# A change to a kernel

A Trainium2 kernel in raw Bass. Each change is traced through the code before it is run; then its result is given, and at the end why.

## The inputs

From the reference program:

~~~python
D_MODEL = 1024
BATCH = 1
SEQ = 256
DEPTH = 2
FOX_HEADS = 4
FOX_HEAD_DIM = 64
MOBA_HEADS = 4
MOBA_HEAD_DIM = 64
MOBA_BLOCK = 256
MOBA_TOPK = 3
MOBA_Q_CHUNK = 32
MLA_HEADS = 8
MLA_NOPE_DIM = 64
MLA_ROPE_DIM = 32
MLA_V_DIM = 64
MLA_Q_RANK = 256
MLA_KV_RANK = 128
ROPE_THETA = 10000.0
T5_BUCKETS = 32
T5_MAX_DISTANCE = 128
Q_BLOCK = 128
D_FF = -(-8 * D_MODEL // (3 * 256)) * 256
RMS_EPS = 1e-6
FOX_W = FOX_HEADS * FOX_HEAD_DIM
MOBA_W = MOBA_HEADS * MOBA_HEAD_DIM
MLA_W = MLA_HEADS * MLA_V_DIM
MIX_WIDTH = FOX_W + MOBA_W + MLA_W
IN_SIZES = (FOX_W, FOX_W, FOX_W, FOX_HEADS, MOBA_W, MOBA_W, MOBA_W, MLA_Q_RANK, MLA_KV_RANK, MLA_ROPE_DIM)
IN_WIDTH = 3 * FOX_W + FOX_HEADS + 3 * MOBA_W + MLA_Q_RANK + MLA_KV_RANK + MLA_ROPE_DIM
DEPTH_2 = 4
CHUNK = 64
N_MIXERS = 3
NORM_EPS = 1e-6
N_SUBLAYER_NORMS = 6
HG_EXPAND = 128
HG_HEADS = D_MODEL // HG_EXPAND
HG_F_DIM = HG_HEADS * HG_EXPAND
HG_V_DIM = D_MODEL // HG_HEADS
HG_BLOCK = 16
HG_MID = HG_BLOCK // 2
def setup_inputs(seed=0):
    out = dict(first_inputs(seed))
    for name, value in second_inputs(seed + 1).items():
        if name != "x":
            out[name + "_2"] = value
    return out
def setup_inputs(seed=0):
    import zlib
    import numpy as np
    out = dict(_drawn_inputs(seed))
    spreads = {}
    factors = {}
    for name, (base, spread) in spreads.items():
        noise = np.random.default_rng([zlib.crc32(name.encode()), seed]).standard_normal(out[name].shape)
        drawn = base * np.exp(spread * noise) if base else spread * noise
        out[name] = __import__('jax').numpy.asarray(drawn.astype(out[name].dtype))
    for name, factor in factors.items():
        out[name] = (out[name] * factor).astype(out[name].dtype)
    return out
~~~

## The kernel

This version passes the check below. Parts that the changes do not touch are left out, as marked.

~~~python
from contextlib import ExitStack, contextmanager
import numpy as np
import concourse.bass as bass
from concourse import mybir
F32 = mybir.dt.float32
F32R = mybir.dt.float32r
U32 = mybir.dt.uint32
ALU = mybir.AluOpType
ACT = mybir.ActivationFunctionType
AXX = mybir.AxisListType.X
P = 128
S = 256
NT = S // P
D = 1024
# ... lines 15 to 24 left out
HD = 64
IN_W = 1956
FOX_Q, FOX_K, FOX_V, MOBA_Q, MOBA_K, MOBA_V, C_Q, C_KV = 0, 256, 512, 772, 1028, 1284, 1540, 1796
ROPE = 32
# ... lines 29 to 47 left out
POOL_ORDER = (3, 2, 1, 0)
# ... lines 49 to 55 left out
def constants():
# ... lines 57 to 65 left out
    half = ROPE // 2
# ... lines 67 to 93 left out
class Steps:
# ... lines 95 to 99 left out
    def step(self, name, sem=None, by=1):
        sem = sem or self.own
        key = sem.name
        self.count[key] = self.count.get(key, 0) + by
        if name:
            self.table[name] = (sem, self.count[key], tuple(i for i, _, _ in self.loops))
        return by
    def alias(self, other, name):
        self.table[other] = self.table[name]
    def sem_of(self, name):
        return self.table[name][0] if name in self.table else self.own
    def at(self, name, back=0):
        if name not in self.table:
            return 1
        sem, value, where = self.table[name]
        mine = {i: reg for i, reg, _ in self.loops}
        for i in where:
            if i not in mine:
                value += (self.trips[i] - 1) * self.per.get((i, sem.name), 0)
        if back:
            value -= back * self.per.get((self.loops[-1][0], sem.name), 0)
        for i in where:
            if i in mine:
                value = mine[i] * self.per.get((i, sem.name), 0) + value
        return value
    def units(self, value, which, ring=None):
        for i, reg, units in self.loops:
# ... lines 127 to 134 left out
        before, r, n = dict(self.count), self.r, self.n
# ... lines 136 to 145 left out
def program(nc, A, out, table, per, trips):
    ctx = ExitStack()
    with ctx:
        def sb(name, shape, dt=F32):
            return ctx.enter_context(nc.sbuf_tensor(name, shape, dt))
        x = sb("x", [P, NT, D])
        xn = sb("xn", [P, NT, D])
        tmp = sb("tmp", [P, D])
# ... lines 154 to 163 left out
        stat = sb("stat", [P, 4, 8])
        half_power = sb("half_power", [P, 8])
        post = [sb(f"post{i}", [P, D]) for i in range(2)]
# ... lines 167 to 169 left out
        at = [0]
# ... lines 171 to 183 left out
        B = [ctx.enter_context(nc.psum_tensor(f"B{i}", [P, 512], F32)) for i in range(4)]
        Yt = ctx.enter_context(nc.psum_tensor("Y", [P, NT, D], F32))
        B += [Yt[:, i // 2, (i % 2) * 512:(i % 2) * 512 + 512] for i in range(4)]
        B = [b[:, :] for b in B]
        def sem(name):
            return ctx.enter_context(nc.semaphore(name))
        tensor_step, scalar_step = sem("tensor_step"), sem("scalar_step")
        vector_step, gpsimd_step = sem("vector_step"), sem("gpsimd_step")
# ... lines 192 to 203 left out
        t5_moved, t5_returned, output_stored = sem("t5_moved"), sem("t5_returned"), sem("output_stored")
# ... lines 205 to 231 left out
        t5_rows = [post[i][:, 0:2 * T5_W].rearrange("p (h j) -> p h j", h=2) for i in range(2)]
# ... lines 233 to 237 left out
        at[0] = 0
# ... lines 239 to 242 left out
        osq, hd = (tmp[:, i * 512:i * 512 + 512].rearrange("p (a b) -> p a b", a=2) for i in range(2))
# ... lines 244 to 255 left out
        at[0] = 0
# ... lines 257 to 270 left out
        at[0] = 0
# ... lines 272 to 277 left out
        rows_c, ident_c = tmp[:, 0:P], tmp[:, P:P + 8]
        bucket = tmp[:, 3 * P:3 * P + T5_W]
# ... lines 280 to 287 left out
        hgrn_units = [(g * D + c * CH) for c in range(4) for g in ((1, 0, 2, 3) if c else (2, 3, 1, 0))]
        def gains(p):
            if p[0] in "MF":
                a, b = {"M": (C_MIXA, C_MIXB), "F": (C_FFNA, C_FFNB)}[p[0]]
                return (lambda k: col[:, a + k:a + k + 1]), (lambda k: col[:, b + k:b + k + 1])
            c = C_SUB + (3 * int(p[0]) + "amb".index(p[1])) * KD
            return (lambda k: col[:, c + k:c + k + 1]), None
# ... lines 295 to 300 stand in the diff
            return p is not None and p[0] not in "MF" and p[1] in "ab"
        def turned_bank(p, t, k):
            if part_of(p) == 2:
                b = ((0, 1) if p in ("0m", "2m", "3m") else (2, 3)) + (4 + 2 * t, 5 + 2 * t)
                return B[b[k // 2]][:, (k % 2) * P:(k % 2) * P + P]
            return B[4 + 2 * t + k // 4][:, (k % 4) * P:(k % 4) * P + P]
        def part_of(p):
# ... lines 308 to 334 left out
        def _(sp):
            st = steps(sp, output_stored)
            def load(src, k=KD):
                slot = st.r % RING
                sp.wait_ge(unit_split, st.units(st.r + 1, 0))
                st.apart()
                n = src.shape[-1]
                sp.dma_start(shape3(raw[slot][:, 0:k * n], k) if k > 1 else raw[slot][:, 0:n], src)\
# ... lines 343 to 348 left out
            def scale_unit(i):
                c = 2 * ADA_W
                src = A["w_ada"][0][2 * i * P:2 * i * P + 2 * P, c:c + D].rearrange("(k p) n -> p k n", p=P)
                if i == 0:
                    sp.wait_ge(early_summed, len(EARLY_SUMMED) + 1)
                    sp.wait_ge(tensor_step, st.at("M0.direct"))
                sp.dma_start(shape3(scale_raw[i], 2), src).then_inc(scale_loaded[i], 16)
            def ffn(p, wgu, wdn):
                def jobs(place):
                    for n, (what, i) in enumerate(jobs_of(p).get(place, ()), job_number(p, place, 0) or 0):
                        slot = n % RING
                        if n >= RING:
                            sp.wait_ge(job_summed, n - RING + 1)
                        if n == 0 or p == "F1":
                            sp.wait_ge(vector_step, st.at(f"M{p[1]}.x1"))
                        if what in ("gate", "scale"):
                            layer, c = (int(p[1]), 2 * ADA_W + D) if what == "gate" else (1, 2 * ADA_W)
                            src = A["w_ada"][layer][2 * i * P:2 * i * P + 2 * P, c:c + D].rearrange("(k p) n -> p k n", p=P)
                            sp.dma_start(shape3(job_raw[slot], 2), src).then_inc(job_loaded[slot], 16)
                        else:
                            src = A["w_ada"][1][i * P:i * P + P, what * ADA_W:what * ADA_W + ADA_W]
                            sp.dma_start(job_raw[slot], src).then_inc(job_loaded[slot], 16)
# ... lines 371 to 401 left out
            def early_unit(k):
                i = k - EARLY_DIRECT
                sp.dma_start(early_raw[i], A["w_ada"][0][k * P:k * P + P, 0:ADA_W]).then_inc(early_loaded[i], 16)
# ... lines 405 to 408 left out
            for t in range(NT):
                sp.dma_start(x[:, t, :], A["x"][0, t * P:t * P + P, :]).then_inc(x_loaded, st.step("x.loaded", x_loaded, 16))
            for k in EARLY_SUMMED:
                early_unit(k)
            for l in range(LAYERS):
# ... lines 414 to 417 left out
                for e in MIX_LOADS[l]:
# ... lines 419 to 427 left out
                    if l == 0 and e == "v_f":
                        for dst, src in ((tri.rearrange("p a b -> p (a b)"), A["K_tri"]), (cs[:, 0].rearrange("p a b -> p (a b)"), A["K_cos"]),
                                         (cs[:, 1].rearrange("p a b -> p (a b)"), A["K_sin"]), (causal, A["K_causal"])):
                            sp.dma_start(dst, src).then_inc(tables_loaded, st.step("tables", tables_loaded, 16))
# ... lines 432 to 437 left out
            for i in range(4):
# ... lines 439 to 443 left out
                elif i == DIFF_LAYER:
                    for e in DIFF_UNITS:
                        load(cols(A["diff_w_in_2"][0], ("qkv".index(e[0]) * 4 + int(e[1])) * CH, CH))
                    out_rows(A["diff_w_out_2"][0])
                else:
                    for c in POOL_ORDER:
                        load(cols(A["pool_w_in_2"][0], c * CH, CH))
# ... lines 451 to 459 stand in the diff
            st = steps(pe, tensor_step, {unit_multiplied.name: RING})
            pe.sem_inc(unit_multiplied, RING)
            def mm3(o, lh, ll, rh, rl, first, last):
                pe.matmul(o, lh, rh, start=first, stop=False)
                pe.matmul(o, lh, rl, start=False, stop=False)
                return pe.matmul(o, ll, rh, start=False, stop=last)
            def unit(rounded=False):
# ... lines 467 to 474 left out
            def stationary(o, name, ready=None, kt=KD, halfway=None):
                hi, lo = unit()
                for c in range(2):
                    if halfway and c:
                        halfway()
                    for k in range(kt):
                        if ready and c == 0 and k % 4 == 0:
                            pe.wait_ge(vector_step, st.at(f"{ready}.h{NT - 1}.{k // 4}"))
                        s = slice(k * CH + c * P, k * CH + c * P + P)
                        mm = mm3(o[:, c * S:c * S + S], hi[:, s], lo[:, s], h_hi[:, k, :], h_lo[:, k, :],
                                 k == 0, k == kt - 1)
                mm.then_inc(unit_multiplied, st.step(name, unit_multiplied))
            def stationary_wide(banks, name, halfway=None):
                hi, lo = unit()
                for c in range(2):
                    if halfway and c:
                        halfway()
                    for k in range(KD):
                        s = slice(k * CH + c * P, k * CH + c * P + P)
# ... lines 494 to 496 left out
            def moving(os, name, n, lh, ll, kt, stride, halfway=None):
                hi, lo = unit()
                for t in range(NT):
                    if halfway and t:
                        halfway()
                    for c, (o, w) in enumerate(os[t]):
                        for k in range(kt):
                            s = slice(k * stride + c * 512, k * stride + c * 512 + w)
                            mm = mm3(o, lh[:, k, t * P:t * P + P], ll[:, k, t * P:t * P + P], hi[:, s], lo[:, s],
                                     k == 0, k == kt - 1)
                mm.then_inc(unit_multiplied, st.step(name, unit_multiplied))
            def into_y(name, lh, ll, first, last):
                hi, lo = unit()
                for t in range(NT):
                    mm = into_y_tile(t, hi, lo, lh, ll, first, last)
                mm.then_inc(unit_multiplied, st.step(name, unit_multiplied))
            def into_y_tile(t, hi, lo, lh, ll, first, last, follower=None, halfway=None):
                for k in range(2):
                    if halfway and k:
                        halfway()
                    for c in range(2):
                        if follower and k == 1 and c == 0:
                            turned_input(follower, 0, 0)
                        s = slice(k * D + c * 512, k * D + c * 512 + 512)
# ... lines 521 to 526 stand in the diff
                    turned_input(follower, 0, 1)
            def into_y_pair(p, names, parts, first, last, before, between=0):
                units = []
                for t in range(NT):
                    for i, (lh, ll) in enumerate(parts):
                        if t == 0:
                            units.append(unit())
# ... lines 534 to 540 stand in the diff
                        mm.then_inc(tensor_step, st.step(f"{p}.y0"))
                if last:
                    st.alias(f"{p}.y1", names[1])
            def turned_input(p, t, g):
                pe.wait_ge(vector_step, st.at(f"{input_of[p]}.x{t}.{g}"))
                for k in range(4 * g, 4 * g + 4):
                    mm = pe.transpose(turned_bank(p, t, k), x[:, t, k * P:k * P + P], ident[:, :])
                    if k % 2:
# ... lines 549 to 554 left out
            def first_pair_folded(p, works):
# ... lines 556 to 561 left out
                pe.wait_ge(vector_step, st.at(f"{p}.lead.half"))
# ... lines 563 to 578 left out
            def first_pair(p, works, turned=False):
# ... lines 580 to 587 left out
                elif turned:
                    units = [unit(True)]
                    split = st.units(st.r + RING, 0)
                    pe.wait_ge(vector_step, st.at(f"{p}.lead.half"))
# ... lines 592 to 596 left out
                else:
# ... lines 598 to 600 left out
                    for i, (work, name) in enumerate(works):
# ... lines 602 to 605 left out
                for i, (work, name) in enumerate(works):
                    work(units[i], 1, p if i == 0 else None)\
                        .then_inc(unit_multiplied, st.step(name, unit_multiplied))
            def by_tokens(o, n):
                def work(w, t, ready, part=None, ks=range(KD)):
                    hi, lo = w
                    out = o[:, t * n:t * n + n]
                    for k in ks:
                        if ready and k % part_of(ready) == 0:
                            pe.wait_ge(vector_step, st.at(f"{ready}.h{t}.{k // part_of(ready)}"))
                        s, rows_of = slice(k * n, k * n + n), slice(t * P, t * P + P)
# ... lines 617 to 621 left out
                        else:
                            mm = mm3(out, h_hi[:, k, rows_of], h_lo[:, k, rows_of], hi[:, s], lo[:, s], k == 0, k == KD - 1)
                    return mm
                return work
            def stationary_half(o, w, c, name=None):
                hi, lo = w
                for k in range(KD):
                    s = slice(k * CH + c * P, k * CH + c * P + P)
                    mm = mm3(o[:, c * S:c * S + S], hi[:, s], lo[:, s], h_hi[:, k, :], h_lo[:, k, :], k == 0, k == KD - 1)
                if name:
                    mm.then_inc(unit_multiplied, st.step(name, unit_multiplied))
            def moving_half(o, w, t, name=None):
                hi, lo = w
                for k in range(KD):
                    s = slice(k * CH, k * CH + CH)
                    mm = mm3(o[:, t * CH:t * CH + CH], h_hi[:, k, t * P:t * P + P], h_lo[:, k, t * P:t * P + P],
# ... lines 638 to 640 left out
            def ffn(p, after=lambda c: None):
# ... lines 642 to 659 left out
                def last_inputs(t, i):
                    if t == 0:
                        pe.wait_ge(vector_step, st.at(f"{p}.{(names[-1], 'last')[i]}.act"))
                (first_pair_folded if folded(p) else first_pair)\
                    (p, ((by_tokens(B[0], CH), f"{p}.first.gate"), (by_tokens(B[1], CH), f"{p}.first.up")))
                if folded(p):
                    def halfway():
                        pe.wait_ge(scalar_step, st.at(f"{p}.first.silu"))
                        spread_inverse(p, B[2])
                    stationary_wide(GATE_BANKS, f"{p}.second.gate", halfway)
                else:
                    pe.wait_ge(scalar_step, st.at(f"{p}.first.silu"))
                    stationary(B[0], f"{p}.second.gate")
                pe.wait_ge(vector_step, st.at(f"{p}.first.mul"))
# ... lines 674 to 677 left out
                mm.then_inc(tensor_step, st.step(f"{p}.first.turned"))
# ... lines 679 to 699 left out
            def mixer1(l):
                p = f"M{l}"
                first = st.r
# ... lines 703 to 705 left out
                def at(e):
                    st.r = first + MIX_LOADS[l].index(e)
# ... lines 708 to 806 left out
                def dense(s):
# ... lines 808 to 830 left out
                    elif s == 11:
# ... lines 832 to 834 left out
                        pe.wait_ge(st.sem_of(f"{p}.acc1"), st.at(f"{p}.acc1"))
# ... lines 836 to 857 left out
                pe.wait_ge(vector_step, st.at(f"{p}.post"))
                out_unit(units["out0"], 0, 1).then_inc(unit_multiplied, st.step(f"{p}.out0", unit_multiplied))
# ... lines 860 to 878 left out
            def hgrn(p):
                def stationary_unit(u, e, c):
                    if c:
                        pe.wait_ge(st.sem_of(f"{p}.{e}{c - 1}.ev"), st.at(f"{p}.{e}{c - 1}.ev"))
                    stationary(B[u], f"{p}.{e}{c}")
                def moving_unit(u, e, c, halfway=None):
                    if c:
                        pe.wait_ge(st.sem_of(f"{p}.{e}{c - 1}.ev"), st.at(f"{p}.{e}{c - 1}.ev"))
                    moving([[(B[u][:, t * CH:t * CH + CH], CH)] for t in range(NT)], f"{p}.{e}{c}", CH, h_hi, h_lo, KD, CH, halfway)
                def scores(c):
                    bi, bx, bs = (0, 2, 3) if c == 3 else (4, 6, 7)
                    pe.wait_ge(vector_step, st.at(f"{p}.qk{c}"))
                    if c == 3:
                        for e in "qfvg":
                            pe.wait_ge(st.sem_of(f"{p}.{e}3.ev"), st.at(f"{p}.{e}3.ev"))
# ... lines 894 to 909 left out
                    for i in range(4):
                        h, t = divmod(i, NT)
                        half = slice(i * P // 2, i * P // 2 + P // 2)
# ... lines 913 to 977 left out
            def diff(p):
                units = {}
                def half(e, c):
                    b = B[{"q2": 1, "q3": 1, "q1": 1, "q0": 2, "k1": 2, "k2": 2, "k3": 2}.get(e, 0)]
                    if c == 0:
# ... lines 983 to 985 left out
                        if before:
                            pe.wait_ge(st.sem_of(f"{p}.{before}.ev"), st.at(f"{p}.{before}.ev"))
# ... lines 988 to 1032 left out
                def out_tile(u, t, halfway=None):
# ... lines 1034 to 1041 left out
                    follower = next_of[p] if t == 1 and u == 3 else None
# ... lines 1043 to 1045 left out
                    elif u == 3:
                        mm.then_inc(tensor_step, st.step(f"{p}.y0"))
# ... lines 1048 to 1077 left out
            def pooling(p):
                first, second, third, fourth = POOL_ORDER
# ... lines 1080 to 1086 left out
                first_pair_folded(p, ((by_tokens(B[first], CH), f"{p}.p{first}"), (by_tokens(B[second], CH), f"{p}.p{second}")))
# ... lines 1088 to 1090 left out
                for g in (first, second, third):
# ... lines 1092 to 1094 left out
                for g in POOL_ORDER:
# ... lines 1096 to 1098 left out
                    for c in range(2):
                        for k in range(2):
                            s = slice((2 * g + k) * CH + c * P, (2 * g + k) * CH + c * P + P)
                            parts = pooled_parts(g)
                            mm = mm3(B[g][:, c * S:c * S + S], hi[:, s], lo[:, s], parts[0][:, k, :], parts[1][:, k, :], k == 0, k == 1)
# ... lines 1104 to 1119 left out
            def columns(name, n, b, src):
                pe.wait_ge(st.sem_of(f"{name}.loaded"), st.at(f"{name}.loaded"))
# ... lines 1122 to 1145 left out
            def between_chunks(c):
# ... lines 1147 to 1156 left out
                elif c == 8:
                    pe.wait_ge(vector_step, st.at("F0.post"))
# ... lines 1159 to 1171 left out
            pe.wait_ge(vector_step, st.at("F1.post"))
# ... lines 1173 to 1177 left out
        def _(act):
# ... lines 1179 to 1181 left out
                act.wait_ge(unit_multiplied, st.units(st.n + 1, 1))
                act.activation(w_hi[st.n % RING][:, 0:n], raw[st.r % RING][:, 0:n], ACT.Copy).then_inc(unit_rounded, 1)
                st.r += 1
                st.n += 1
            def copy(out, in_, scale=1.0):
                return act.activation(out, in_, ACT.Copy, scale=scale)
            def square(name, i, src):
                st.apart()
# ... lines 1190 to 1195 stand in the diff
                    hi(lead)
                    to_h(p, 0)
                    act.wait_ge(st.sem_of(f"{post}.y1"), st.at(f"{post}.y1"))
                    square(f"{post}.psq1", 5, Yt[:, 1, :])
                    act.wait_ge(vector_step, st.at(f"{prev}0.1"))
                    square(f"{p}.sq0", 0, x[:, 0, :])
                    hi(lead)
                    to_h(p, 1)
                    act.wait_ge(vector_step, st.at(f"{prev}1.1"))
                    square(f"{p}.sq1", 1, x[:, 1, :])
                    return
                for t in range(NT):
                    if post:
                        act.wait_ge(st.sem_of(f"{post}.y{t}"), st.at(f"{post}.y{t}"))
                        square(f"{post}.psq{t}", 4 + t, Yt[:, t, :])
                    if lead and t == 0:
                        hi(lead)
                    if p and (t == 0 or not post):
                        act.wait_ge(vector_step, st.at(f"{prev}{t}"))
                        square(f"{p}.sq{t}", t, x[:, t, :])
                if p:
                    to_h(p, 0)
                    if post:
                        act.wait_ge(vector_step, st.at(f"{prev}1"))
                        square(f"{p}.sq1", 1, x[:, 1, :])
# ... lines 1221 to 1223 left out
            def by_token(out, bank):
                for t in range(NT):
                    mm = act.activation(out[:, t, :], bank[:, t * CH:t * CH + CH], ACT.Identity, scale=stat[:, 2, t:t + 1])
# ... lines 1227 to 1230 left out
            def to_h(p, t, a=None, b=None):
                a, b = gains(p) if a is None else (a, b)
# ... lines 1233 to 1241 left out
            def ffn(p, lead, after=lambda c: None):
# ... lines 1243 to 1246 left out
                def body(tag, prev, before=True):
# ... lines 1248 to 1251 left out
                    if folded(p) and before:
                        move_low(p, tag, "gate", GATE_BANKS)
                        act.wait_ge(vector_step, st.at(f"{p}.{tag}.scaled"))
                        act.activation(tmp[:, 0:2 * S], gate_scaled, ACT.Silu).then_inc(scalar_step, st.step(f"{p}.{tag}.silu"))
                    elif folded(p):
                        act.wait_ge(gpsimd_step, st.at(f"{p}.rs"))
                        for t in range(NT):
                            mm = act.activation(tmp[:, t * S:t * S + S], B[0][:, t * S:t * S + S], ACT.Silu, scale=stat[:, 2, t:t + 1])
                        mm.then_inc(scalar_step, st.step(f"{p}.{tag}.silu"))
                    else:
                        act.activation(tmp[:, 0:2 * S], B[0], ACT.Silu).then_inc(scalar_step, st.step(f"{p}.{tag}.silu"))
# ... lines 1263 to 1274 left out
                    act.activation(a_hi[:, 0:2, :].rearrange("p a b -> p (a b)"), tmp[:, 2 * S:4 * S] if before else B[6], ACT.Copy)\
                        .then_inc(scalar_step, st.step(f"{p}.{tag}.ahi"))
                body("first", None, False)
                body("second", "first")
                after(1)
                if jobs_of(p):
                    prev = "second"
                    for c, tag in enumerate(chunks_of(p), 2):
# ... lines 1283 to 1289 left out
                act.wait_ge(unit_multiplied, st.at(f"{p}.last.gate"))
                if folded(p):
                    act.wait_ge(vector_step, st.at(f"{p}.last.scaled"))
                act.activation(tmp[:, 0:2 * S], gate_scaled if folded(p) else B[0], ACT.Silu).then_inc(scalar_step, st.step(f"{p}.last.silu"))
                hi(2 * D)
                act.wait_ge(vector_step, st.at(f"{p}.last.mul"))
                act.activation(h_hi[:, 0:2, :], shape3(tmp[:, 2 * S:4 * S], 2), ACT.Copy)\
                    .then_inc(scalar_step, st.step(f"{p}.last.ahi"))
# ... lines 1298 to 1306 left out
            def mixer1(l):
                p = f"M{l}"
                first = st.r - 2
# ... lines 1310 to 1376 left out
                def group_squares(kind, last):
                    n, a, b = GROUPS[kind]
                    act.wait_ge(vector_step, st.at(f"{p}.ob{last}"))
# ... lines 1380 to 1498 left out
            def diff(p):
# ... lines 1500 to 1518 left out
                def squares(u):
# ... lines 1520 to 1523 left out
                    act.activation(tmp[:, 0:2 * S], B[3], ACT.Square).then_inc(scalar_step, st.step(f"{p}.osq{u}"))
# ... lines 1525 to 1559 left out
            def pooling(p):
# ... lines 1561 to 1566 left out
                first, second, third, fourth = POOL_ORDER
# ... lines 1568 to 1581 left out
                for g in POOL_ORDER:
                    act.wait_ge(st.sem_of(f"{p}o.tr{g}"), st.at(f"{p}o.tr{g}"))
# ... lines 1584 to 1599 left out
            for t in range(NT):
                square(f"M0.sq{t}", t, x[:, t, :])
            for t in range(NT):
                act.wait_ge(gpsimd_step, st.at(f"M0.rs{t}"))
                act.activation(xn[:, t, :], x[:, t, :], ACT.Identity, scale=stat[:, 2, t:t + 1]).then_inc(scalar_step, st.step(f"M0.xn{t}"))
# ... lines 1605 to 1637 left out
            for s, p in enumerate(names):
# ... lines 1639 to 1647 left out
        def _(dve):
# ... lines 1649 to 1654 left out
            def lo_first(p, n):
                dve.wait_ge(unit_rounded, st.units(st.n + 1, 1))
                lo_part(0, n // 2).then_inc(vector_step, st.step(f"{p}.lead.half"))
# ... lines 1658 to 1668 left out
            def ts(o, i, a, b, op0=ALU.mult, op1=ALU.add):
                return dve.tensor_scalar(o, i, a, b, op0, op1) if b is not None else \
# ... lines 1671 to 1675 left out
            def pre(p, t):
                dve.wait_ge(gpsimd_step, st.at(f"{p}.rs{t}"))
                for g in range(2):
                    ts(xn[:, t, g * 512:g * 512 + 512], x[:, t, g * 512:g * 512 + 512], stat[:, 2, t:t + 1], None)\
                        .then_inc(vector_step, st.step(f"{p}.xn{t}.{g}"))
            def boundary(done, p, n=0, factor=1.0, lead=0):
                def post_norm(t):
                    dve.wait_ge(gpsimd_step, st.at(f"{done}.prs{t}"))
                    dve.wait_ge(st.sem_of(f"{done}.post"), st.at(f"{done}.post"))
                    if t:
                        dve.wait_ge(vector_step, st.at(f"{done}.x0"))
                    dve.scalar_tensor_tensor(tmp[:, :], Yt[:, t, :], stat[:, 2, 4 + t:5 + t], post[n][:, :],
                                             ALU.mult, ALU.mult)
# ... lines 1689 to 1694 stand in the diff
                    if t:
                        dve.wait_ge(vector_step, st.at(f"{done}.x0"))
                    for g in range(2):
                        s = slice(g * 512, g * 512 + 512)
                        dve.scalar_tensor_tensor(tmp[:, s], Yt[:, t, s], stat[:, 2, 4 + t:5 + t], post[n][:, s],
                                                 ALU.mult, ALU.mult)
                        dve.drain()
# ... lines 1702 to 1707 stand in the diff
                    lo_first(p, lead)
                    post_norm_halves(1)
                    to_h(p, 1)
                    lo_second(lead)
                    return
                post_norm(0)
                if modulated(p):
                    lo_first(p, lead)
                    pre(p, 0)
                    post_norm(1)
# ... lines 1718 to 1724 left out
                post_norm(1)
                if p:
                    dve.wait_ge(vector_step, st.at(f"{done}.x1"))
# ... lines 1728 to 1731 left out
            def to_h(p, t, a=None, b=None):
                a, b = gains(p) if a is None else (a, b)
                for g in range(KD // part_of(p)):
                    to_h_part(p, t, g, a, b)
            def to_h_part(p, t, g, a=None, b=None):
                    a, b = gains(p) if a is None else (a, b)
# ... lines 1738 to 1742 left out
                    elif b:
                        for k in range(n * g, n * g + n):
                            ts(tmp[:, k * P:k * P + P], part(k), a(k), b(k))
                        dve.drain()
                    for k in range(n * g, n * g + n):
# ... lines 1748 to 1750 left out
                        elif b:
                            i = dve.tensor_tensor(o, tmp[:, k * P:k * P + P], h, ALU.subtract)
# ... lines 1753 to 1755 left out
            def ffn(p, lead, after=lambda c: None):
                def jobs(place):
                    for n, (what, i) in enumerate(jobs_of(p).get(place, ()), job_number(p, place, 0) or 0):
# ... lines 1759 to 1779 left out
                def join(tag, which, banks):
                    dve.wait_ge(scalar_step, st.at(f"{p}.{tag}.{which}_low"))
                    for c in range(2):
                        s = slice(c * S, c * S + S)
# ... lines 1784 to 1796 left out
                def body(tag, prev, before=True, c=0):
# ... lines 1798 to 1808 left out
                    tt(tmp[:, 2 * S:4 * S], tmp[:, 0:2 * S], gate_scaled if wide(p, tag) else B[1], ALU.mult)\
# ... lines 1810 to 1834 left out
                dve.wait_ge(scalar_step, st.at(f"{p}.last.silu"))
                dve.wait_ge(unit_multiplied, st.at(f"{p}.last.up"))
                tt(tmp[:, 2 * S:4 * S], tmp[:, 0:2 * S], B[1], ALU.mult)\
                    .then_inc(vector_step, st.step(f"{p}.last.mul"))
                dve.wait_ge(scalar_step, st.at(f"{p}.last.ahi"))
                tt(h_lo[:, 0:2, :], shape3(tmp[:, 2 * S:4 * S], 2), h_hi[:, 0:2, :].bitcast(F32), ALU.subtract)\
                    .then_inc(vector_step, st.step(f"{p}.last.act"))
# ... lines 1842 to 1903 left out
            def gate_gain(p, g, rows, gains):
                dve.wait_ge(tensor_step, st.at(rows))
                dve.wait_ge(st.sem_of(gains), st.at(gains))
                for c in range(2):
                    tt(g[:, c * 512:c * 512 + 512], g[:, c * 512:c * 512 + 512], B[(6, 7)[c] if p[0] == "M" else (2, 3)[c]], ALU.mult)\
                        .then_inc(vector_step, st.step(f"{p}.post"))
            def mixer1(l):
                p = f"M{l}"
                first = st.r - 2
                def at(e):
                    st.r = first + MIX_LOADS[l].index(e)
# ... lines 1915 to 1941 left out
                for t in range(NT):
                    ts(lat[:, t, 0:CH], lat[:, t, 0:CH], stat[:, 2, 2 * t:2 * t + 1], None)
                    ts(lat[:, t, CH:CH + P], lat[:, t, CH:CH + P], stat[:, 2, 2 * t + 1:2 * t + 2], None).then_inc(vector_step, st.step(f"{p}.latn{t}"))
# ... lines 1945 to 1999 left out
                def normed(kind):
                    n, a, b = GROUPS[kind]
                    dve.wait_ge(gpsimd_step, st.at(f"{p}.ors.{kind}"))
                    for t in range(NT):
                        ts(osb[:, t, a:b], osb[:, t, a:b], stat[:, 2, 3 * t + n:3 * t + n + 1], None).then_inc(vector_step, st.step(f"{p}.on.{kind}"))
# ... lines 2005 to 2065 left out
            def hgrn(p):
# ... lines 2067 to 2070 left out
                def forget(c):
# ... lines 2072 to 2076 left out
                    tt(hf, shape3(B[0], 2), spread(hgrn_row, slice(0, P)), ALU.mult).then_inc(vector_step, st.step(f"{p}.f{c}.ev"))
# ... lines 2078 to 2106 left out
                def products(c):
                    i = c % 2
                    dve.wait_ge(unit_multiplied, st.at(f"{p}.q{c}"))
                    tt(hq, shape3(B[1], 2), spread(hgrn_row, slice(0, P)), ALU.mult).then_inc(vector_step, st.step(f"{p}.q{c}.ev"))
# ... lines 2111 to 2199 left out
            def diff(p):
# ... lines 2201 to 2215 left out
                def move_queries(u):
                    dve.wait_ge(unit_multiplied, st.at(f"{p}.q{u}"))
                    dve.scalar_tensor_tensor(dq[:, 2 * u:2 * u + 2, :], shape3(B[2 if u == 0 else 1], 2), HD ** -0.5,
                                             spread(diff_row, slice(0, P)), ALU.mult, ALU.mult).then_inc(vector_step, st.step(f"{p}.q{u}.ev"))
# ... lines 2220 to 2292 left out
            def pooling(p):
# ... lines 2294 to 2305 left out
                first, second, third, fourth = POOL_ORDER
                for _ in range(3):
                    lo(KD * CH)
                to_group(first)
# ... lines 2310 to 2313 left out
                to_out(first)
# ... lines 2315 to 2368 left out
            def between_chunks(c):
                if c == 3:
                    lower_bounds_in()
                elif c == 5:
                    lower_bounds()
                    gate_gain("F0", post[1], "F0.rows2", "F0.gain")
# ... lines 2375 to 2377 left out
            def gate_of_last(c):
                if c == 7:
                    gate_gain("F1", post[1], "F1.rows2", "F1.gain")
# ... lines 2381 to 2388 left out
            for s, p in enumerate(names):
# ... lines 2390 to 2396 left out
        def _(pool):
            st = steps(pool, gpsimd_step)
            def rms(name, after, i0, i1, n, i2=1):
                pool.wait_ge(scalar_step, st.at(after))
                st.apart()
                a = slice(i0, i1, i2)
                pool.tensor_scalar(stat[:, 1, a], stat[:, 0, a], 1.0 / n, EPS, ALU.mult, ALU.add).then_inc(gpsimd_step, st.step(f"{name}.ms"))
                pool.wait_ge(gpsimd_step, st.at(f"{name}.ms"))
                st.apart()
# ... lines 2406 to 2411 stand in the diff
                    .then_inc(gpsimd_step, st.step(f"{post}.prs{t}.ms"))
                pool.wait_ge(gpsimd_step, st.at(f"{post}.prs{t}.ms"))
                pool.tensor_tensor(stat[:, 2, i:i + 1], stat[:, 1, i:i + 1], half_power[:, 0:1], ALU.pow)\
                    .then_inc(gpsimd_step, st.step(f"{post}.prs{t}"))
            def unshifted(p, t):
                _, b = gains(p)
                for g in range(4):
# ... lines 2419 to 2423 left out
            def boundary(post, p):
                for t in range(NT):
                    if folded(post):
                        folded_rms(post, t)
                    elif post:
                        rms(f"{post}.prs{t}", f"{post}.psq{t}", 4 + t, 5 + t, D)
# ... lines 2430 to 2435 left out
                if unscaled(p):
                    rms(f"{p}.rs", f"{p}.sq1", 0, 2, D)
                    pool.wait_ge(gpsimd_step, st.at(f"{p}.rs"))
                    for t in range(NT):
                        d = pool.tensor_scalar(inverse_diagonal[:, t * P:t * P + P], ident[:, :], stat[:, 2, t:t + 1], 0.0, ALU.mult, ALU.add)
                    d.then_inc(gpsimd_step, st.step(f"{p}.diagonal"))
                    pool.tensor_scalar(stat[:, 3, 0:2], stat[:, 1, 0:2], EPS, 0.0, ALU.mult, ALU.add).then_inc(gpsimd_step, st.step(f"{p}.eps"))
# ... lines 2443 to 2455 left out
            def group_norm(p, kind):
                n, a, b = GROUPS[kind]
                both = slice(n, n + 4, 3)
                pool.wait_ge(scalar_step, st.at(f"{p}.osq.{kind}1"))
                st.apart()
                pool.tensor_scalar(stat[:, 1, both], stat[:, 0, both], 1.0 / (b - a), EPS, ALU.mult, ALU.add)\
# ... lines 2462 to 2464 left out
                pool.tensor_tensor(stat[:, 2, both], stat[:, 1, both], half_power[:, 0:2], ALU.pow)\
                    .then_inc(gpsimd_step, st.step(f"{p}.ors.{kind}"))
            def mixer1(l):
                p = f"M{l}"
                for n, i0, w in (("q", 0, CH), ("k", 1, P)):
                    pool.wait_ge(scalar_step, st.at(f"{p}.sqk1"))
                    st.apart()
                    pool.tensor_scalar(stat[:, 1, i0:4:2], stat[:, 0, i0:4:2], 1.0 / w, EPS, ALU.mult, ALU.add).then_inc(gpsimd_step, st.step(f"{p}.lms{n}"))
                pool.wait_ge(gpsimd_step, st.at(f"{p}.lmsk"))
                st.apart()
                pool.tensor_tensor(stat[:, 2, 0:4], stat[:, 1, 0:4], half_power[:, 0:4], ALU.pow).then_inc(gpsimd_step, st.step(f"{p}.rsl"))
# ... lines 2476 to 2494 left out
                for e in ("uq.ev", "uq.ev1"):
                    pool.wait_ge(st.sem_of(f"{p}.{e}"), st.at(f"{p}.{e}"))
                    st.apart()
                half = ROPE // 2
                for tag, v, heads in (("q", qlat, MLA_H), ("k", None, 1)):
                    if v is None:
                        x1 = lat[:, :, 384:384 + half]
                        x2 = lat[:, :, 384 + half:384 + ROPE]
                        o1, o2 = krot[:, :, 0:half], krot[:, :, half:ROPE]
                        c_, s_ = cs[:, 0], cs[:, 1]
                        r = [m_[:, 0:NT * half].rearrange("p (t d) -> p t d", t=NT) for m_ in rot]
                    else:
                        x1, x2 = v[:, :, :, HD:HD + half], v[:, :, :, HD + half:]
                        o1, o2 = x1, x2
                        c_, s_ = (cs[:, i].unsqueeze(2).to_broadcast([P, NT, heads, half]) for i in range(2))
                        r = [m_.rearrange("p (t h d) -> p t h d", t=NT, h=heads) for m_ in rot]
                    for i, (a, b) in enumerate(((x1, c_), (x2, s_), (x2, c_), (x1, s_))):
# ... lines 2512 to 2562 left out
            def constants_for(i):
                pool.wait_ge(vector_step, st.at("F1.x1" if i == 0 else f"{i - 1}m.x1"))
# ... lines 2565 to 2593 left out
            pool.memset(ones[:, :], 1.0).then_inc(gpsimd_step, st.step("half"))
# ... lines 2595 to 2597 left out
            pool.wait_ge(gpsimd_step, st.at("half"))
# ... lines 2599 to 2623 left out
            pool.memset(tmp[:, :], 0.0).then_inc(gpsimd_step, st.step("M0.zero_scale"))
            pool.wait_ge(gpsimd_step, st.at("M0.zero_scale"))
            pool.dma_start(tmp[0:1, :], A["b_ada"][0:1, 2 * ADA_W:2 * ADA_W + D]).then_inc(scale_bias_loaded, 16)
# ... lines 2627 to 2634 left out
            pool.wait_ge(vector_step, st.at("M0.x1"))
# ... lines 2636 to 2654 left out
            pool.wait_ge(vector_step, st.at("F0.x1"))
# ... lines 2656 to 2658 left out
            def post_gain(s):
                i, j = divmod(s, 3)
                if s >= 2:
                    pool.wait_ge(vector_step, st.at(f"{names[s - 2]}.x1"))
                pool.dma_start(post[s % 2][:, :], A["norm_gains_2"][i, 2 * j + 1:2 * j + 2, :].to_broadcast([P, D]))\
                    .then_inc(post_gain_loaded[s % 2], st.step(f"{names[s]}.post", post_gain_loaded[s % 2], 16))
            pool.wait_ge(vector_step, st.at("M1.x1"))
            post_gain(0)
            boundary("F1", names[0])
            pool.wait_ge(vector_step, st.at("F1.x1"))
# ... lines 2669 to 2696 left out
~~~

## The check

Each version is built for the chip and then run in the instruction-level simulator with its race detector on. The run must end, and the outputs must be finite and agree with the reference within bounds. A version can fail by a data race, a semaphore race, a deadlock, NaN or inf, wrong values, a read of memory that it has not written, or a refusal by the build. The simulator fills memory that was never written with NaN and refuses most reads of bytes that still belong to an earlier tile.

## Change 1, to the kernel above

~~~diff
--- before.py
+++ after.py
@@ -295,6 +295,7 @@
         def hgrn_bank(t, g):
             return 2 * t if g else 4 + 2 * t
         names = [f"{i}{c}" for i in range(4) for c in "amb"]
+        names_of_all = names
         input_of = dict(zip(names, ["F1"] + names))
         next_of = {p: n for n, p in input_of.items()}
         def folded(p):
@@ -451,9 +452,12 @@
                     load(A["pool_w_group_2"][0].rearrange("g (k p) n -> p (g k) n", p=P))
                     out_rows(A["pool_w_out_2"][0], POOL_ORDER)
                 ffn(f"{i}b", A["ffn2_w_in_2"][i], A["ffn2_w_out_2"][i])
-            for t in range(NT):
-                sp.wait_ge(vector_step, st.at(f"3b.x{t}"))
-                sp.dma_start(out[0, t * P:t * P + P, :], x[:, t, :]).then_inc(output_stored, st.step(f"out{t}", output_stored, 16))
+            sp.wait_ge(vector_step, st.at("3b.x0"))
+            sp.dma_start(out[0, 0:P, :], x[:, 0, :]).then_inc(output_stored, st.step("out0", output_stored, 16))
+            for g in range(2):
+                s = slice(g * 512, g * 512 + 512)
+                sp.wait_ge(vector_step, st.at(f"3b.x1.{g}"))
+                sp.dma_start(out[0, P:2 * P, s], x[:, 1, s]).then_inc(output_stored, st.step("out1", output_stored, 16))
             sp.wait_ge(output_stored, st.at("out1"))
         @block.tensor
         def _(pe):
@@ -521,6 +525,14 @@
                         mm = mm3(B[4 + 2 * t + c], lh[:, k, t * P:t * P + P], ll[:, k, t * P:t * P + P],
                                  hi[:, s], lo[:, s], first and k == 0, last and k == 1)
                 return mm
+            def into_y_tile_by_columns(p, hi, lo, lh, ll):
+                for c in range(2):
+                    for k in range(2):
+                        s = slice(k * D + c * 512, k * D + c * 512 + 512)
+                        mm = mm3(B[6 + c], lh[:, k, P:2 * P], ll[:, k, P:2 * P], hi[:, s], lo[:, s], False, k == 1)
+                    if c == 0:
+                        mm.then_inc(tensor_step, st.step(f"{p}.y1.half"))
+                return mm
             def finish_pair(mm, name, follower):
                 mm.then_inc(unit_multiplied, st.step(name, unit_multiplied))
                 if follower:
@@ -534,7 +546,10 @@
                             st.r += between if i == 0 else 0
                         before(t, i)
                         follower = next_of.get(p) if last and t == 1 and i == 1 and unscaled(next_of.get(p)) else None
-                        mm = into_y_tile(t, *units[i], lh, ll, first and i == 0, last and i == 1, follower)
+                        if p == names_of_all[-1] and t == 1 and i == 1:
+                            mm = into_y_tile_by_columns(p, *units[i], lh, ll)
+                        else:
+                            mm = into_y_tile(t, *units[i], lh, ll, first and i == 0, last and i == 1, follower)
                         if t:
                             finish_pair(mm, names[i], follower)
                     if last and t == 0:
@@ -1190,6 +1205,14 @@
                 act.drain()
                 act.activation(junk[:, 0:src.shape[-1]], src, ACT.Square, accum_out=stat[:, 0, i:i + 1]).then_inc(scalar_step, st.step(name))
             def boundary(post, p, prev=None, lead=0):
+                if p is None:
+                    act.wait_ge(tensor_step, st.at(f"{post}.y0"))
+                    square(f"{post}.psq0", 4, Yt[:, 0, :])
+                    act.wait_ge(tensor_step, st.at(f"{post}.y1.half"))
+                    square(f"{post}.psq1.0", 6, Yt[:, 1, 0:512])
+                    act.wait_ge(st.sem_of(f"{post}.y1"), st.at(f"{post}.y1"))
+                    square(f"{post}.psq1", 5, Yt[:, 1, 512:D])
+                    return
                 if unscaled(p):
                     act.wait_ge(st.sem_of(f"{post}.y0"), st.at(f"{post}.y0"))
                     square(f"{post}.psq0", 4, Yt[:, 0, :])
@@ -1689,6 +1712,19 @@
                     dve.drain()
                     dve.scalar_tensor_tensor(x[:, t, :], tmp[:, :], factor, x[:, t, :], ALU.mult, ALU.add)\
                         .then_inc(vector_step, st.step(f"{done}.x{t}"))
+                def last_tile():
+                    halves = [slice(g * 512, g * 512 + 512) for g in range(2)]
+                    dve.wait_ge(vector_step, st.at(f"{done}.x0"))
+                    for g, y in enumerate((f"{done}.y1.half", f"{done}.y1")):
+                        dve.wait_ge(st.sem_of(y), st.at(y))
+                        dve.scalar_tensor_tensor(tmp[:, halves[g]], Yt[:, 1, halves[g]], factor, post[n][:, halves[g]],
+                                                 ALU.mult, ALU.mult).then_inc(vector_step, st.step(f"{done}.weighted{g}"))
+                    dve.wait_ge(gpsimd_step, st.at(f"{done}.prs1"))
+                    for g in range(2):
+                        dve.wait_ge(vector_step, st.at(f"{done}.weighted{g}"))
+                        dve.scalar_tensor_tensor(x[:, 1, halves[g]], tmp[:, halves[g]], stat[:, 2, 5:6], x[:, 1, halves[g]],
+                                                 ALU.mult, ALU.add).then_inc(vector_step, st.step(f"{done}.x1.{g}"))
+                    st.alias(f"{done}.x1", f"{done}.x1.1")
                 def post_norm_halves(t):
                     dve.wait_ge(gpsimd_step, st.at(f"{done}.prs{t}"))
                     dve.wait_ge(st.sem_of(f"{done}.post"), st.at(f"{done}.post"))
@@ -1702,6 +1738,10 @@
                         dve.scalar_tensor_tensor(x[:, t, s], tmp[:, s], factor, x[:, t, s], ALU.mult, ALU.add)\
                             .then_inc(vector_step, st.step(f"{done}.x{t}.{g}"))
                     st.alias(f"{done}.x{t}", f"{done}.x{t}.1")
+                if p is None:
+                    post_norm(0)
+                    last_tile()
+                    return
                 if unscaled(p):
                     post_norm_halves(0)
                     to_h(p, 0)
@@ -2406,6 +2446,11 @@
                 pool.tensor_tensor(stat[:, 2, a], stat[:, 1, a], half_power[:, 0:(i1 - i0 + i2 - 1) // i2],
                                            ALU.pow).then_inc(gpsimd_step, st.step(name))
             def folded_rms(post, t):
+                if post == names[-1] and t:
+                    pool.wait_ge(scalar_step, st.at(f"{post}.psq1.0"))
+                    pool.tensor_scalar(stat[:, 3, 1:2], stat[:, 0, 6:7], 1.0 / D, stat[:, 3, 1:2], ALU.mult, ALU.add)\
+                        .then_inc(gpsimd_step, st.step(f"{post}.prs1.half"))
+                    pool.wait_ge(gpsimd_step, st.at(f"{post}.prs1.half"))
                 pool.wait_ge(scalar_step, st.at(f"{post}.psq{t}"))
                 i = 4 + t
                 pool.tensor_scalar(stat[:, 1, i:i + 1], stat[:, 0, i:i + 1], 1.0 / D, stat[:, 3, t:t + 1], ALU.mult, ALU.add)\
~~~

### Trace

1. Hunks in order.
 - `names_of_all = names`: a new name for the list ending in "3b".
 - SP end: the store of `x[:, 1, :]` becomes two 512-column DMAs that wait on `3b.x1.0` and `3b.x1.1`. All use `output_stored`.
 - PE: `into_y_tile_by_columns` writes B[6], then B[7], and steps `3b.y1.half` on `tensor_step`.
 - `into_y_pair`: calls it for "3b", t=1, i=1.
 - ACT `boundary` with `p is None`: squares into stat[:, 0, 4], [6] and [5].
 - DVE `last_tile`: weights Yt[:, 1] by halves into tmp, then adds into x[:, 1].
 - DVE `boundary`: takes that branch when p is None.
 - Pool `folded_rms`: folds stat[:, 0, 6] into stat[:, 3, 1].

2. Does `names_of_all` resolve correctly? It is bound beside `names` in the enclosing function. `names` runs 0a, 0m, 0b, ..., 3b, so index -1 is "3b". This is the p that `ffn(f"{i}b", ...)` uses at i=3.

3. Are the SP counts right? The increments are out0 = 16, then out1 = 32, then out1 again = 48. `st.at("out1")` gives the last recorded value, 48, which is the total over the three DMAs. No partial value is waited on, so completion order between the DMAs is irrelevant. Store g reads only x[:, 1, g half] after `x1.g`. While store 0 runs, DVE writes the other half. The SP part holds.

4. Are the PE sums intact? In the old order, tile 1 with i=1 ran k=0 over c=0,1 and then k=1 over c=0,1. The new order is c=0 with k=0,1 (six matmuls into B[6]), then c=1 (six into B[7]). Each slice is `k * D + c * 512`, with the same operands. The old start flag was `first and i == 0 and ...`, false at i=1, and the new one is False. The columns of each bank receive the same terms.

 The condition lacks `last`. If an unfinished pair also took this path, it would set stop at k=1. The Trainium skill says last_mm has no observable effect on hardware, and start is false either way. Extra `y1.half` steps would only raise the recorded value to the last one. The callers' lines are left out, but nothing printed breaks here.

5. Does each signal cover its matmuls? `y1.half` is attached to the last matmul into B[6]. The final matmul into B[7] goes to `finish_pair`, which increments `unit_multiplied`, and `y1` is aliased to `names[1]`. The matmul carrying y1.half does not also carry the unit increment. The Trainium skill says matmuls complete in program order, so y1.half covers every B[6] write. PE then writes B[7] while others read B[6], and these are separate banks.

6. Is the statistic right? ACT writes psq0 to slot 4, the sum over columns 0..511 to slot 6, and the sum over 512..1023 to slot 5. stat is [P, 4, 8], so slot 6 is inside. Pool waits `psq1.0` and forms stat[3,1] = slot6/D + eps term. It then waits `prs1.half` and `psq1` and forms stat[1,5] = slot5/D + stat[3,1]. That equals the full mean square plus the eps term. The eps value was written earlier on Pool, and the t=0 round has already waited on `prs0.ms`, a later Pool instruction. stat[3,0] is not changed. Each square drains ACT before reusing junk. The values are right.

7. Is DVE arithmetic right? Before: tmp = Y * rs * post, then x += factor * tmp. Now: tmp = Y * factor * post, then x += tmp * rs. The product is the same up to rounding. `stat[:, 2, 5:6]` is read after `prs1`. Both tmp writes follow the wait on `x0`, which read tmp. Each x write waits for its `weighted{g}`. The gain was waited on in `post_norm(0)` via `{done}.post`. `x1` is aliased to `x1.1`.

8. What orders the two readers of tile 1 in PSUM? The old `post_norm(1)` began with `dve.wait_ge(gpsimd_step, st.at(f"{done}.prs{t}"))`. Pool's prs1 waited on ACT's psq1, so DVE read Yt[:, 1] only after ACT had finished with it. In `last_tile` that wait now stands after both weighted reads.

 For B[6], ACT waits `3b.y1.half` and runs `square(f"{post}.psq1.0", 6, Yt[:, 1, 0:512])`. DVE waits `3b.x0` and `3b.y1.half`, then reads `Yt[:, 1, halves[0]]`. Yt[:, 1, 0:512] is exactly B[6], all 128 partitions for both.

9. Does another wait close it? DVE's `x0` comes after prs0, which covers psq0 only, and psq0 read tile 0. ACT waits on no DVE step between psq0 and psq1. So neither chain reaches the other's tile-1 access. For B[7] both wait for `y1`: ACT reads 512:D for psq1 and DVE reads halves[1] for weighted1. These are likewise unordered.

10. Can they meet in time? After `y0`, PE still has tile 1 with i=0 (twelve matmuls) and six of i=1 before y1.half. That gives ACT time for psq0 and DVE some time for tile 0, so both may be parked on the same semaphore value and start together. Each streams 512 columns. If DVE is late, an overlap at B[6] is only possible, but the missing ordering exists on every schedule. The Trainium skill states that ScalarE-read with VectorE-read on one bank × quadrant raises PSUM_COLLISION, reads against reads included, and colliding readers mostly get wrong data.

11. Could it hang? PE does not wait on the new steps in printed code. ACT needs only PE, Pool needs ACT, DVE needs PE and Pool, and SP needs DVE. There is no cycle.

12. Weighing: the arithmetic, counts and stores hold. The one fault is the pair of same-bank reads in B[6] and B[7] by ACT and DVE, whose ordering went with the moved `prs1` wait. The forecast is a PSUM bank conflict. The doubt is whether the detector counts two reads as a conflict. If it does not, the values agree and the version passes.

Verdict before the run: it fails with a data race (chance of passing: 33 in 100).

### Result

The version failed with a data race.

~~~text
PsumBankConflict: PSUM bank conflict (core 0): DVE READ(Y) and the earlier Activation READ(Y) both use PSUM bank 6, partitions 0-31, and nothing orders them: the earlier instruction is Activation instruction #1717 and engine DVE is only synchronized with Activation instructions through #1716.
Prior Instruction I-15925 : ACT Activation out=[dt.bfloat16@junk_set:[[1024, 128], [1, 512]], dt.float32@stat_set+6:[[32, 128], [1, 1]]] in=[dt.float32@Y_set+1024:[[2048, 128], [1, 512]], 0, 1, 0] func=ActivationFunctionType.Square  update:S[scalar_step]++1
Current Instruction I-19188 : DVE TensorScalarPtr wait:S[tensor_step]>=409 out=[dt.float32@tmp_set:[[1024, 128], [1, 512]]] in=[dt.float32@Y_set+1024:[[2048, 128], [1, 512]], 0.5, dt.float32@post1_set:[[1024, 128], [1, 512]]] op0=AluOpType.mult reverse0=False op1=AluOpType.mult reverse1=False apply_transpose=False is_tensor_scalar_addr=False is_scalar_tensor_tensor=True is_tensor_tensor_scan=False negate_second_output=False  update:S[vector_step]++1
~~~

## Trying a fix

Steps 8 and 9 found it: DVE #I-19188, the `weighted0` read of PSUM bank 6, waits only for `tensor_step` 409 and knows Activation through #1716, not #1717, the `psq1.0` square. Bank 7 has the same gap between `psq1` and `weighted1`. Each weighting must wait for its own square.

~~~diff
--- before.py
+++ after.py
@@ -1716,5 +1716,5 @@
                     halves = [slice(g * 512, g * 512 + 512) for g in range(2)]
                     dve.wait_ge(vector_step, st.at(f"{done}.x0"))
-                    for g, y in enumerate((f"{done}.y1.half", f"{done}.y1")):
+                    for g, y in enumerate((f"{done}.psq1.0", f"{done}.psq1")):
                         dve.wait_ge(st.sem_of(y), st.at(y))
                         dve.scalar_tensor_tensor(tmp[:, halves[g]], Yt[:, 1, halves[g]], factor, post[n][:, halves[g]],
~~~

`st.sem_of(y)` now gives `scalar_step`, so DVE reads bank 6 after `psq1.0` and bank 7 after `psq1`. Each square follows the matmuls of its bank, so the matmul order is kept through ACT. ACT waits on no DVE step there, so no cycle arises, and no count changes. The weighting still precedes the `prs1` wait. What remains is a second fault hidden by this one, in the new stores or in left-out users of the `stat` slots; that looks unlikely. Chance of passing: 90 in 100.

The patched version passed the check.

The run confirms that waiting for each half's square removes the reported conflict and that the values agree; the patched version was not run on a chip. The patch cures the fault. It gives up the overlap of a half's weighting with the square of that same half, though `weighted0` may still overlap `psq1`. ACT could instead wait for `weighted0` and `weighted1`. No run tested the bank 7 wait alone.

## Why change 1 failed

The deciding rule comes from the message: two engines that access one PSUM bank and quadrant with nothing ordering them are a bank conflict, reads against reads included; the Trainium skill's PSUM page says that on the chip they collide if they access it at the same time. Before the change, `post_norm(1)` waited for `prs1` ahead of its read, and Pool reached that step only after ACT's square of tile 1. The skill's page says that colliding readers mostly get wrong data, so on a chip the values could be wrong if the reads overlap.

The trace in hindsight. The forecast was right, and steps 8 and 9 decided it. Step 6 took the `folded_rms` path for "3b", which the printed body of `folded` bears out (`p[1] in "ab"`); step 4 left the callers' lines open. The result settles the doubt in step 12: the detector does count two reads of one bank as a conflict. The bank 7 pair of step 9 is not reported; the patched version waits for `psq1` there, so it does not have that gap. The overlap in time discussed in step 10 was not tried on a chip.

To carry over. When a change moves a wait below a PSUM read so that the read can start earlier, check which other engine's read or write of the same bank and quadrant that wait had ordered; two reads by ACT and DVE there need an order as well.
